# A change to a kernel

A Trainium2 kernel in raw Bass. Each change is traced through the code before it is run; then its result is given, and at the end why.

## The inputs

From the reference program:

~~~python
D_MODEL = 1024
BATCH = 1
SEQ = 128
DEPTH = 1
DEC_BATCH = 1
DEC_SEQ = 512
PAST_LEN = 256
GRID_W = 64
N_HEADS = 8
HEAD_DIM = 64
V_HEAD_DIM = 2 * HEAD_DIM
Q_WIDTH = N_HEADS * 2 * HEAD_DIM
ATTN_WIDTH = N_HEADS * V_HEAD_DIM
ROPE_AXIS_DIM = HEAD_DIM // 2
ROPE_BASE = 10000.0
Q_BLOCK = 128
CHUNK = 128
GMLP_WIDTH = D_MODEL
N_GMLP_GROUPS = 8
GMLP_GROUP_DIM = GMLP_WIDTH // N_GMLP_GROUPS
N_EXPERTS = 16
EC_CAPACITY_FACTOR = 2
D_EXPERT = 2048
IN_WIDTH = 2 * Q_WIDTH + ATTN_WIDTH + 2 * GMLP_WIDTH + 2 * D_MODEL
EPS = 1e-6
kernel_name = "hybrid_diffattn_gmlp_ecmoe_prefix_step"
_drawn_inputs = setup_inputs
def setup_inputs(seed: int = 0) -> dict:
    key = jax.random.key(seed)
    ks = jax.random.split(key, 32)
    f32 = jnp.float32
    nrm = lambda k, shape, s: jax.random.normal(k, shape, f32) * s
    D = D_MODEL
    return {
        'x_prompt': nrm(ks[0], (BATCH, SEQ, D), 1.0),
        'x_sample': nrm(ks[1], (DEC_BATCH, DEC_SEQ, D), 1.0),
        'cache_k': nrm(ks[2], (DEC_BATCH, DEPTH, PAST_LEN, N_HEADS, 2, HEAD_DIM), 1.0),
        'cache_v': nrm(ks[3], (DEC_BATCH, DEPTH, PAST_LEN, N_HEADS, V_HEAD_DIM), 1.0),
        'c': nrm(ks[4], (DEC_BATCH, D), 1.0),
        'c_ctx': nrm(ks[5], (D,), 1.0),
        'w_ada': nrm(ks[6], (DEPTH, D, 6 * D), D ** -0.5),
        'b_ada': nrm(ks[7], (DEPTH, 6 * D), 0.02),
        'norm1_g': 1.0 + nrm(ks[8], (DEPTH, D), 0.02),
        'norm2_g': 1.0 + nrm(ks[9], (DEPTH, D), 0.02),
        'w_in': nrm(ks[10], (DEPTH, D, IN_WIDTH), D ** -0.5),
        'q_norm_g': 1.0 + nrm(ks[11], (DEPTH, HEAD_DIM), 0.02),
        'k_norm_g': 1.0 + nrm(ks[12], (DEPTH, HEAD_DIM), 0.02),
        'lambda_q1': nrm(ks[13], (DEPTH, HEAD_DIM), 0.1),
        'lambda_k1': nrm(ks[14], (DEPTH, HEAD_DIM), 0.1),
        'lambda_q2': nrm(ks[15], (DEPTH, HEAD_DIM), 0.1),
        'lambda_k2': nrm(ks[16], (DEPTH, HEAD_DIM), 0.1),
        'subln_g': 1.0 + nrm(ks[17], (DEPTH, V_HEAD_DIM), 0.02),
        'gmlp_ln_g': 1.0 + nrm(ks[18], (DEPTH, GMLP_WIDTH), 0.02),
        'gmlp_ln_b': nrm(ks[19], (DEPTH, GMLP_WIDTH), 0.02),
        'w_spatial': nrm(ks[20], (DEPTH, N_GMLP_GROUPS, CHUNK, CHUNK), CHUNK ** -0.5),
        'b_spatial': 1.0 + nrm(ks[21], (DEPTH, N_GMLP_GROUPS, CHUNK), 0.02),
        'w_out': nrm(ks[22], (DEPTH, D, D), D ** -0.5),
        'w_router': nrm(ks[23], (DEPTH, D, N_EXPERTS), D ** -0.5),
        'w_gate_e': nrm(ks[24], (DEPTH, N_EXPERTS, D, D_EXPERT), D ** -0.5),
        'w_up_e': nrm(ks[25], (DEPTH, N_EXPERTS, D, D_EXPERT), D ** -0.5),
        'w_down_e': nrm(ks[26], (DEPTH, N_EXPERTS, D_EXPERT, D), D_EXPERT ** -0.5),
    }
def setup_inputs(seed=0):
    import zlib
    import numpy as np
    out = dict(_drawn_inputs(seed))
    spreads = {}
    factors = {'norm1_g': 3.367,
     'norm2_g': 2.952,
     'q_norm_g': 8.0,
     'k_norm_g': 3.112,
     'lambda_q1': 4.781,
     'lambda_k1': 5.044,
     'lambda_q2': 4.768,
     'lambda_k2': 4.994,
     'subln_g': 3.882,
     'gmlp_ln_g': 5.567,
     'gmlp_ln_b': 5.296,
     'b_spatial': 4.607}
    for name, (base, spread) in spreads.items():
        noise = np.random.default_rng([zlib.crc32(name.encode()), seed]).standard_normal(out[name].shape)
        drawn = base * np.exp(spread * noise) if base else spread * noise
        out[name] = __import__('jax').numpy.asarray(drawn.astype(out[name].dtype))
    for name, factor in factors.items():
        out[name] = (out[name] * factor).astype(out[name].dtype)
    return out
~~~

## The kernel

This version passes the check below. Parts that the changes do not touch are left out, as marked.

~~~python
from contextlib import ExitStack
import numpy as np
import concourse.bass as bass
from concourse import mybir
F32 = mybir.dt.float32
F32R = mybir.dt.float32r
U32 = mybir.dt.uint32
ALU = mybir.AluOpType
ACT = mybir.ActivationFunctionType
AX = mybir.AxisListType
P = 128
D = 1024
KT = D // P
LAT = 512
CTX = 128
NL = LAT // P
# ... lines 17 to 23 left out
G = 8
E = 16
FE = 2048
CAP_L = 2 * LAT // E
# ... lines 28 to 32 left out
CW = 512
CK = 4
# ... lines 35 to 60 left out
    before = [m for m in range(n) if RAW_SLOT[m] == RAW_SLOT[n]]
# ... lines 62 to 74 left out
    before = [m for m in SPLIT[:SPLIT_AT[n]] if split_slot(m) == split_slot(n)]
# ... lines 76 to 87 left out
NROWS = 40 + 6 * KT
# ... lines 89 to 117 left out
def unit_groups(u):
    h, t = u // NT, u % NT
    own = groups_a(u - 2) if u >= 2 else []
# ... lines 121 to 143 left out
STRIP = 32
COLS_X = CAP_L + STRIP
PARTS_X = COLS_X // STRIP
QUARTER = D // 4
# ... lines 148 to 151 left out
ORDER = list(range(NT))
PLACE = {t: p for p, t in enumerate(ORDER)}
def second_halves():
    first = ORDER[0]
    steps = [("C", 0), ("N", first, 0), ("W", first, 1), ("X", first, 0), ("X", ORDER[1], 0), ("N", first, 1), ("R", first)]
    for p in range(1, NL):
        t, before = ORDER[p], ORDER[p - 1]
        steps += [("X", before, 1), ("S", before), ("N", t, 0), ("W", t, 1), ("L", before), ("N", t, 1)]
        if p < NL - 1:
            steps += [("P", before), ("R", t), ("X", ORDER[p + 1], 0)]
# ... lines 162 to 176 stand in the diff
GROUP = [range(NL), range(NL, NT)]
def pieces_of(step):
    if step[0] in "WX":
# ... lines 180 to 186 stand in the diff
    before = [p for m, p in enumerate(P2[:n]) if bank2(m) == bank2(n)]
    return before[-1] if before else None
def emptier(p):
    return "act" if p[0] == "X" else "context" if p[0] == "W" and p[1] == NL else "dve"
def emptied_piece2(n):
    who = emptier(P2[n])
    return who, sum(1 for p in P2[:n + 1] if emptier(p) == who)
def constants():
    half = HD // 4
# ... lines 196 to 198 left out
    ang = np.concatenate([row, row, col, col], axis=-1).astype(np.float32)
# ... lines 200 to 204 left out
    rope = np.stack([a.reshape(NT, P, HD).transpose(1, 0, 2) for a in (cos, sin)], axis=1)
    ident = np.eye(P, dtype=np.float32)
# ... lines 207 to 213 left out
    return {"rope": rope.reshape(P, -1), "ident": ident, "hilo": hilo, "pick": pick.reshape(P, -1), "quarter": quarter}
def trunk_program(nc, A, O_y, O_ys, O_k, O_v):
    def scratch(name, shape):
        return nc.dram_tensor(name, shape, F32, kind="Internal").ap()
    q_d, k_d, v_d = (scratch(n, [TOK, D]) for n in ("q_scr", "k_scr", "v_scr"))
    xn_d = [scratch("xn_scr_l", [LAT, D]), scratch("xn_scr_c", [CTX, D])]
# ... lines 220 to 255 left out
    def place(name, shape, dt=F32, offset=None):
        size = 4 * int(np.prod(shape[1:]))
        o = at[0] if offset is None else offset
        assert o + size <= end, (name, o + size - end)
        if offset is None:
            at[0] += (size + 31) // 32 * 32
        return nc.alloc_sbuf_tensor_at(name, list(shape), dt, offset=o)
# ... lines 263 to 270 left out
    ident = place("ident_sb", [P, P])
# ... lines 272 to 296 left out
    WORK = at[0]
# ... lines 298 to 303 left out
    rows = place("rows", [NROWS, P], offset=WORK + 4 * NT * D + 4096)
# ... lines 305 to 339 left out
    assert at[0] <= WORK
    at[0] = WORK + 4 * NT * D
    o_t = place("o_t", [P, NT, D])
# ... lines 343 to 345 left out
    m_hi = place("m_hi", [P, NT, KT, P], F32R, offset=MID)
    m_lo = place("m_lo", [P, NT, KT, P], F32R, offset=MID + 4 * KT * TOK)
    x2 = place("x2", [P, NT, D], offset=WORK)
    xw = place("xw", [P, 2 * CW], offset=WORK + 4 * NT * D)
    p_sq = place("p_sq", [P, D], offset=WORK + 4 * NT * D + 4 * D)
    xn = [place(f"xn{i}", [P, D], offset=WORK + 8 * NT * D + 4 * D * i) for i in range(2)]
    gate1 = place("gate1", [P, 2, D], offset=KEEP)
    h2T = [place(f"h2T{i}", [P, KT, P], offset=WORK + 4 * NT * D + 12 * D + 4 * D * i) for i in range(2)]
    cst = place("cst", [P, 2, E], offset=KEEP + 8 * D)
# ... lines 355 to 359 left out
    older = place("older", [P, E])
    chosen = place("chosen", [P, E])
    assert at[0] <= KEEP + 4 * (5 * NT + 2 * NPAST) * P
    at[0] = KEEP + 4 * (5 * NT + 2 * NPAST) * P + 8 * D
    gate_l = place("gate_l", [2 * E, 2 * CAP_L])
    idx_ul = place("idx_ul", [2 * E, CAP_L], U32)
    idx_fl = place("idx_fl", [2 * E, 2 * CAP_L])
    gate_r = place("gate_r", [2 * E, 2 * CAP_L])
    idx_rl = place("idx_rl", [2 * E, 2 * CAP_L])
    gate_x = place("gate_x", [E, CAP_C])
    gate_sx = place("gate_sx", [E, 4, STRIP])
    idx_ux = place("idx_ux", [E, CAP_C], U32)
# ... lines 372 to 377 stand in the diff
    amp_x = place("amp_x", [P, KT, COLS_X])
    shift_x = place("shift_x", [P, KT, COLS_X])
    gate2_l = place("gate2_l", [P, CW])
    gate2_c = place("gate2_c", [P, CW // 2])
    yeg_l = place("yeg_l", [P, CW])
    yeg_c = place("yeg_c", [P, CW // 2])
    xm = place("xm", [P, KT, COLS_X])
    assert at[0] <= LOW
    at[0] = KEEP
    xe = place("xe", [P, KT, COLS_X])
    hT = place("hT", [P, 3, FE // P, STRIP])
    sg = place("sg", [P, 3, CW])
# ... lines 390 to 395 stand in the diff
    assert at[0] <= WORK - 512
    xg = place("xg", [P, PARTS_X, QUARTER], offset=WORK)
    xt = place("xt", [P, PARTS_X, KT, STRIP], offset=WORK + 4 * COLS_X * KT)
    raw_w = [place(f"raw_w{i}", [P, CK, CW], offset=offset) for i, offset in enumerate((WORK + 4 * 2 * COLS_X * KT, WORK + 4 * NT * D + 12 * D))]
# ... lines 400 to 402 left out
    bank_all = nc.alloc_psum_tensor("banks", [P, 8, CW], F32)
    def bank(i):
        return bank_all[:, i, :]
    with ctx:
        def sem(name):
            return ctx.enter_context(nc.semaphore(name))
        def sems(names):
            return [sem(n) for n in names.split()]
        raw_in = [sem(f"raw_in{i}") for i in range(NRAWE + NOWN)]
        hi_done, lo_done, chunk_read = sems("hi_done lo_done chunk_read")
        dve_self, pool_self = sems("dve_self pool_self")
        rows_in, const_in, lam_in, wsp_in, ln_in, wr_in = sems("rows_in const_in lam_in wsp_in ln_in wr_in")
        x_load = [sem(f"x_load{t}") for t in range(NT)]
        rowsT_done, cols_ready, cond_ready, lam_sums, lam_exps = sems("rowsT_done cols_ready cond_ready lam_sums lam_exps")
        var_ready, log_ready, root_done = sems("var_ready log_ready root_done")
        ssum_ready, xn_ready, amp_ready, h_hi_ready, h_ready, k_hi, k_lo = sems("ssum_ready xn_ready amp_ready h_hi_ready h_ready k_hi k_lo")
        ada_done, m4_ready, conv_done, conv_ready = sems("ada_done m4_ready conv_done conv_ready")
        grow_out = [sem(f"grow_out{i}") for i in range(2)]
        piece_done, piece_out_act, piece_out_dve = sems("piece_done piece_out_act piece_out_dve")
        tab_ready, wspT_done, wspT_ready = sems("tab_ready wspT_done wspT_ready")
        sq_free, rstd_ready, swp_ready, qk_ready = sems("sq_free rstd_ready swp_ready qk_ready")
        qk_out = [sem(f"qk_out{i}") for i in range(2)]
        stage_out = [sem(f"stage_out{i}") for i in range(NSTAGE)]
        stage_mul, zn_pre, zn_ready = sems("stage_mul zn_pre zn_ready")
        qk_in, v_in = sem("qk_in"), [sem(f"v_in{i}") for i in range(2)]
        half_done, gate_out, gate_mul = sems("half_done gate_out gate_mul")
        tr_done, qk_hi = sems("tr_done qk_hi")
        tr_emptied = {"qk": sem("qk_lo"), "a": sem("aT_ready")}
        sc_done, max_done, exp_done = ([sem(f"{n}{i}") for i in range(2)] for n in ("sc_done", "max_done", "exp_done"))
        a_done, pv_done, o_ready, osq_ready, og_ready = sems("a_done pv_done o_ready osq_ready og_ready")
        merged, mhi_ready, gate1_in, x2_first, x2_ready, x2_sq, xn2_ready, x2_out = sems("merged mhi_ready gate1_in x2_first x2_ready x2_sq xn2_ready x2_out")
        xn_out = [sem(f"xn_out{i}") for i in range(2)]
        x2_in = [sem(f"x2_in{t}") for t in range(NT)]
        p2_done, p2_emptied, p2_out_act, p2_out_context, rstd2_ready, wrs_ready, ones_ready = sems("p2_done p2_emptied p2_out_act p2_out_context rstd2_ready wrs_ready ones_ready")
        p2_out = {"dve": p2_emptied, "act": p2_out_act, "context": p2_out_context}
        lgb_ready, lge_ready, aff_ready, top_ready, idx_ready, idxg_ready = sems("lgb_ready lge_ready aff_ready top_ready idx_ready idxg_ready")
# ... lines 439 to 444 stand in the diff
        block = ctx.enter_context(nc.Block(no_gpsimd_drain=True))
        def qk_parts(h, first, ps):
            p = h % 2
            if first < 4:
# ... lines 449 to 455 left out
        def wait_read(eng, n):
            b = n // 2
            kind, j = BLOCKS[b]
            if kind == "wo":
                eng.wait_ge(p2_done, P2.index(("W", ORDER[-1] if j else NT - 1, j)) + 1)
# ... lines 461 to 467 left out
        def wait_emptied(eng, step):
            who, count = emptied_piece2(P2.index(step))
            eng.wait_ge(p2_out[who], count)
        @block.sync
        def _(sp):
# ... lines 473 to 487 left out
            for i, name in enumerate(["lambda_q1", "lambda_k1", "lambda_q2", "lambda_k2"]):
                sp.dma_start(lamv[:, i, :], A[name].broadcast_to([P, HD])).then_inc(lam_in, 16)
            sp.dma_start(g_sub[:, :], A["subln_g"].broadcast_to([P, VD])).then_inc(lam_in, 16)
            for i, name in enumerate(["q_norm_g", "k_norm_g"]):
                sp.dma_start(tab[:, i, :, :, :].rearrange("p a t d -> p (a t d)"), A["rope"]).then_inc(lam_in, 16)
                sp.dma_start(gain[:, i, :], A[name].broadcast_to([P, HD])).then_inc(lam_in, 16)
            sp.dma_start(w_sp[:, :, :], A["w_spatial"].rearrange("z g p q -> p (z g) q")).then_inc(wsp_in, 16)
            sp.dma_start(w_r[:, :, :], A["w_router"].rearrange("z (k p) e -> p (z k) e", p=P)).then_inc(wr_in, 16)
# ... lines 496 to 529 left out
            for i in range(2):
                sp.dma_start(gate1[:, i, :], gate_d[i, 0:1, :].broadcast_to([P, D])).then_inc(gate1_in, 16)
# ... lines 532 to 541 left out
            def store_tile(t):
# ... lines 543 to 546 left out
                sp.dma_start(xn_d[0][t * P:(t + 1) * P, :] if t < NL else xn_d[1], xn[p % 2][:, :]).then_inc(xn_out[p % 2], 16)
# ... lines 548 to 551 left out
            sp.wait_ge(p2_done, P2.index(("W", NL, 0)) + 1)
            for i in range(4, 8):
                load_expert(i)
            sp.wait_ge(p2_done, P2.index(("W", NL, 1)) + 1)
            for i in range(8, NEX - 3):
                load_expert(i)
            store_tile(NL)
# ... lines 559 to 565 stand in the diff
                c = slice(CW // 2 * i, CW // 2 * i + CW // 2)
                sp.dma_start(gate2_c[STRIP * i:STRIP * i + STRIP, :], gate_d[1, 1:2, c].broadcast_to([STRIP, CW // 2])).then_inc(gate2_in, 16)
            def expert_loads(e, odd, last):
                for i in range(EC):
                    j = i + NEX
# ... lines 571 to 573 left out
                    if not isinstance(e, int):
                        sp.lower_val(src.offset * 4)
# ... lines 576 to 583 left out
        def _(act):
# ... lines 585 to 596 left out
            for i, name in enumerate(["c", "c_ctx", "norm1_g", "norm2_g"]):
                v = A[name]
                flat = v.rearrange("(k p) -> k p", p=P) if len(v.shape) == 1 else v.rearrange("z (k p) -> (z k) p", p=P)
                act.dma_start(rows[8 * i:8 * i + 8, :], flat).then_inc(rows_in, 16)
            act.dma_start(rows[32:40, :], A["b_spatial"].rearrange("z g p -> (z g) p")).then_inc(rows_in, 16)
            act.dma_start(rows[40:NROWS, :], A["b_ada"].rearrange("z (k p) -> (z k) p", p=P)).then_inc(rows_in, 16)
            act.dma_start(ident[:, :], A["ident"]).then_inc(rows_in, 16)
            def take_ada(a):
# ... lines 605 to 608 left out
                nc.scalar.activation(m4[:, i % 2, :], bank(ada_bank(a)), ACT.Copy).then_inc(m4_ready, 1)
# ... lines 610 to 624 left out
            def first_hi(k):
                n = 2 * FIRST_K
                act.wait_ge(raw_in[RAW_SLOT[n]], raw_count(n))
                nc.scalar.activation(w_hi[:, split_slot(n), k], raw_slot(RAW_SLOT[n])[:, k], ACT.Copy).then_inc(*((k_hi, 1) if k < CK - 1 else (hi_done, 1)))
# ... lines 629 to 632 left out
            act.dma_start(hilo[:, :], A["hilo"]).then_inc(const_in, 16)
            act.dma_start(pick[:, :, :].rearrange("p a b -> p (a b)"), A["pick"]).then_inc(const_in, 16)
            act.dma_start(b12[:, :], A["b_ada"].rearrange("z (a n) -> (z a) n", n=CW)).then_inc(const_in, 16)
            act.dma_start(quarter[:, :], A["quarter"]).then_inc(quarter_in, 16)
# ... lines 637 to 726 left out
            def gate(m):
# ... lines 728 to 730 left out
                nc.scalar.activation(gate_s[:, m % NT, :], bank(6 + m % 2), ACT.Tanh, scale=0.5).then_inc(gate_out, 1)
# ... lines 732 to 751 left out
            for u in range(NU):
                own, qk = unit_groups(u)
# ... lines 754 to 782 left out
            for what, t, *half in STEPS:
# ... lines 784 to 815 left out
                elif what == "D":
                    act.wait_ge(p2_done, P2.index(("W", ORDER[-1], 1)) + 1)
                    for out, src in ((amp_x, amp2[:, :, :]), (shift_x, mcol[:, 2, :, :])):
                        nc.scalar.activation(out[:, :, 0:CAP_L], src[:, :, 0:1].broadcast_to([P, KT, CAP_L]), ACT.Copy).then_inc(ampx_ready, 1)
                        nc.scalar.activation(out[:, :, CAP_L:COLS_X], src[:, :, 1:2].broadcast_to([P, KT, STRIP]), ACT.Copy).then_inc(ampx_ready, 1)
                elif what == "X":
# ... lines 822 to 824 left out
                    if PLACE[t] >= 2 and half == 0:
                        act.wait_ge(p2_done, P2.index(("L", ORDER[PLACE[t] - 2], 0)) + 1)
# ... lines 827 to 834 left out
            def expert(e):
                act.wait_ge(chunk_read, e * EC + KT)
                for part in PARTS:
                    nc.scalar.activation(sg[:, part, :], bank(part), ACT.Silu).then_inc(sg_ready, 1)
# ... lines 839 to 842 left out
        def _(dve):
# ... lines 844 to 874 left out
            nc.vector.tensor_copy(cols[:, :], bank(7)[:, 0:NROWS]).then_inc(cols_ready, 1)
            def conv(a):
                i = ADA_AT[a]
                dve.wait_ge(conv_done, i + 1)
                if a in GATES:
# ... lines 880 to 882 left out
                    nc.vector.tensor_scalar(grow[:, g % 2, :], bank(7)[0:2, :], 0.5 if g < 2 else 1.0, None, ALU.mult).then_inc(conv_ready, 1)
                else:
                    bias = cols[:, 40 + 4 * a:44 + 4 * a].unsqueeze(2).broadcast_to([P, 4, 2])
                    nc.vector.tensor_tensor(mcol[:, VEC[a], 4 * (a % 2):4 * (a % 2) + 4, :], bank(7)[:, 0:8].rearrange("p (k c) -> p k c", c=2),
                                            bias, ALU.add).then_inc(conv_ready, 1)
# ... lines 888 to 899 left out
            def qk_first():
                n = pending[0]
                dve.wait_ge(piece_out_act, emptied_before(PIECE_AT[n, NT - 1] + 1, "act"))
                nc.vector.tensor_reduce(var[:, 0:8 * NT], qk_sq[:, :, :].rearrange("p t (s d) -> p (t s) d", d=HD), axis=AX.X,
                                        op=ALU.add).then_inc(sq_free, 1)
                dve.wait_ge(sq_free, i_qk[0] + 1)
                nc.vector.tensor_scalar(var[:, 0:8 * NT], var[:, 0:8 * NT], 1.0 / HD, EPS, ALU.mult, ALU.add).then_inc(var_ready, 1)
            def qk_rest():
# ... lines 908 to 918 left out
                nc.vector.tensor_tensor(qk_raw[i % 2][:, :, :], qk_raw[i % 2][:, :, :], qk_swp[i % 2][:, :, :], ALU.add).then_inc(qk_ready, 1)
# ... lines 920 to 927 left out
            def normed(tiles):
                t0, t1 = tiles[0], tiles[-1] + 1
                dve.wait_ge(ssum_ready, t1)
                nc.vector.tensor_scalar(var[:, t0:t1], newton[:, t0:t1], 1.0 / D, EPS, ALU.mult, ALU.add).then_inc(var_ready, 1)
# ... lines 932 to 945 left out
            def first_lo(k):
                n = 2 * FIRST_K
                dve.wait_ge(*((k_hi, k + 1) if k < CK - 1 else (hi_done, 1)))
                nc.vector.tensor_tensor(w_lo[:, split_slot(n), k], raw_slot(RAW_SLOT[n])[:, k], w_hi[:, split_slot(n), k],
                                        ALU.subtract).then_inc(*((k_lo, 1) if k < CK - 1 else (lo_done, 1)))
# ... lines 951 to 953 left out
            amplitude(amp1, 1, 16, 0, CK).then_inc(amp_ready, 1)
# ... lines 955 to 962 left out
            amplitude(amp1, 1, 16, CK, KT).then_inc(amp_ready, 1)
# ... lines 964 to 971 left out
            def spatial(i):
                dve.wait_ge(wspT_done, i + 1)
                nc.vector.tensor_copy(wspT[:, 4 * i:4 * i + 4, :].rearrange("p g q -> p (g q)"), bank(6)[:, :]).then_inc(wspT_ready, 1)
# ... lines 975 to 977 left out
            nc.vector.tensor_reduce(lam[:, 0:2], lamv[:, :, :].rearrange("p (a b) d -> p a b d", b=2)[:, :, 0, :], axis=AX.X,
                                    op=ALU.add).then_inc(lam_sums, 1)
            spatial(0)
            for b in range(FIRST_K, FIRST_B):
# ... lines 982 to 1007 left out
                if (kind, j) == ("v", 1):
# ... lines 1009 to 1011 left out
                    nc.vector.tensor_scalar(var[:, 0:NT], mv[:, :, 1], EPS, None, ALU.add).then_inc(var_ready, 1)
# ... lines 1013 to 1036 left out
                if b == SPATIAL_AFTER:
                    for i in range(2 * NT):
# ... lines 1039 to 1043 left out
                        nc.vector.tensor_tensor(w, bank(n % RING).rearrange("p (g c) -> p g c", c=P), bias, ALU.add).then_inc(piece_out_dve, 1)
                    dve.wait_ge(piece_out_dve, emptied_before(PIECE_AT["sp", 2 * NT - 1] + 1, "dve"))
            link(amplitude(amp2, 3, 24, 0, KT))
            def combine(u):
# ... lines 1048 to 1054 left out
                nc.vector.scalar_tensor_tensor(out=p_0[:, p, 0:nk], in0=p_1[:, p, 0:nk], scalar=rin[:, 1:2], in1=p_0[:, p, 0:nk],
                                               op0=ALU.mult, op1=ALU.add).then_inc(a_done, 1)
            def gated(m):
# ... lines 1058 to 1063 left out
                nc.vector.scalar_tensor_tensor(out=w, in0=gate_s[:, t, :], scalar=1.0, in1=w, op0=ALU.add, op1=ALU.mult).then_inc(gate_mul, 1)
            def router_weights():
# ... lines 1066 to 1069 left out
                nc.vector.tensor_reduce(cpart[:, :, :], w_rc[:, :, :, :].rearrange("p c k e -> p c e k"), axis=AX.X, op=ALU.add).then_inc(wrs_ready, 1)
# ... lines 1071 to 1086 left out
            def heads_ask(first, last):
                c = slice(first * H, last * H)
                dve.wait_ge(osq_ready, NU - NT + last)
                nc.vector.tensor_scalar(var[:, c], var[:, c], 1.0 / VD, EPS, ALU.mult, ALU.add).then_inc(var_ready, 1)
# ... lines 1091 to 1094 left out
            for u in range(NU):
                own, qk = unit_groups(u)
# ... lines 1097 to 1099 left out
                for s in range(2):
# ... lines 1101 to 1103 left out
                    link(nc.vector.tensor_reduce(nb, src, axis=AX.X, op=ALU.max))
# ... lines 1105 to 1121 left out
            def again(a):
                return a.unsqueeze(1).broadcast_to([2 * E, 2, CAP_L])
            def piece2(step):
                n = P2.index(step)
                dve.wait_ge(p2_done, n + 1)
                return bank(bank2(n))
            def output_half(t, half):
                if t == 0 and half == 0:
                    dve.wait_ge(gate1_in, 32)
                dve.wait_ge(x2_in[t], 16)
                ps = piece2(("W", t, half))
                c = slice(half * CW, (half + 1) * CW)
                s = (t + half) % 2
                own = xw[:, s * CW:s * CW + CW]
# ... lines 1136 to 1156 stand in the diff
                dve.wait_ge(xmc_done, 1)
                nc.vector.tensor_tensor(xe[:, :, own], xm[:, :, own], shift_x[:, :, own], ALU.add).then_inc(xec_ready, 1)
            for what, t, *half in STEPS:
                if what == "C":
                    nc.vector.memset(gate_sx[:, :, :], 0.0)
# ... lines 1162 to 1164 left out
                elif what == "M":
# ... lines 1166 to 1168 left out
                    link(nc.vector.scalar_tensor_tensor(out=w, in0=gate_s[:, t, :], scalar=1.0, in1=w, op0=ALU.add, op1=ALU.mult))
                    for h in range(H):
                        c = slice(h * VD, (h + 1) * VD)
                        last = nc.vector.scalar_tensor_tensor(out=o_t[:, t, c], in0=o_t[:, t, c], scalar=rstd[:, t * H + h:t * H + h + 1],
                                                              in1=ob[:, t, c], op0=ALU.mult, op1=ALU.add)
# ... lines 1174 to 1178 left out
                elif what == "T":
                    for half in range(2):
                        ps = piece2((what, t, half))
                        dve.wait_ge(mhi_ready, 2 * t + half + 1)
                        c = slice(4 * half, 4 * half + 4)
                        nc.vector.tensor_tensor(m_lo[:, t, c, :], ps.rearrange("p (k t) -> p k t", k=4), m_hi[:, t, c, :],
                                                ALU.subtract).then_inc(p2_emptied, 1)
                elif what == "W":
                    if t < NL:
                        output_half(t, half[0])
                elif what == "V":
                    output_half(NL, t)
# ... lines 1191 to 1197 stand in the diff
                    dve.wait_ge(x2_sq, SQUARES.index((t, half[0])) + 1)
                    part = newton[:, 24 + t:25 + t]
                    if half[0] == 0:
                        link(nc.vector.tensor_scalar(part, newton[:, 8 + t:9 + t], 1.0 / D, EPS, ALU.mult, ALU.add))
                    else:
                        nc.vector.tensor_scalar(var[:, t:t + 1], newton[:, 16 + t:17 + t], 1.0 / D, part, ALU.mult, ALU.add).then_inc(var_ready, 1)
                elif what == "R":
                    finish_rsqrt(1, t, (rstd2_ready, PLACE[t] + 1))
                elif what == "L":
                    g = LG_PLACE[t]
                    nc.vector.scalar_tensor_tensor(out=lg[:, g, :], in0=piece2((what, t, 0))[:, 0:E], scalar=rstd[:, t:t + 1], in1=cst[:, int(t == NL), :],
                                                   op0=ALU.mult, op1=ALU.add).then_inc(p2_emptied, 1)
                    wait_emptied(dve, (what, t, 0))
                    link(nc.vector.tensor_reduce(rst[:, g, 2:3], lg[:, g, :], axis=AX.X, op=ALU.max))
                    nc.vector.tensor_scalar(rst[:, g, 0:1], rst[:, g, 2:3], -1.0, None, ALU.mult).then_inc(lgb_ready, 1)
                elif what == "U":
                    group = GROUP[t]
                    g, n = slice(group[0], group[-1] + 1), len(group)
# ... lines 1216 to 1218 left out
                elif what == "A":
# ... lines 1220 to 1225 left out
                elif what == "K":
                    latent = t < CAP_L // 8
                    rnd = t if latent else t - CAP_L // 8
                    rounds, aff, gates, places = (CAP_L // 8, affL, gate_l, idx_ul) if latent else (CAP_C // 8, affC, gate_x, idx_ux)
                    c = slice(8 * rnd, 8 * rnd + 8)
# ... lines 1231 to 1235 left out
                    elif latent:
                        nc.vector.tensor_copy(gate_l[:, CAP_L:], gate_l[:, 0:CAP_L])
                        nc.vector.tensor_copy(twice(gate_r), again(gate_l[:, 0:CAP_L][:, ::-1])).then_inc(top_ready, 1)
# ... lines 1239 to 1248 left out
                elif what == "J" and t == 0:
                    ps = piece2((what, t, 0))
                    gate_a, gate_b = ps[:, 0:E], ps[:, 3 * E:4 * E]
                    link(nc.vector.tensor_copy(older[:, :], gate_b))
                    link(nc.vector.tensor_tensor(chosen[:, :], gate_a, older[:, :], ALU.is_ge))
                    nc.vector.tensor_scalar(others[:, :], chosen[:, :], -1.0, 1.0, ALU.mult, ALU.add)
                    nc.vector.tensor_tensor(gate_l2[:, :], gate_a, older[:, :], ALU.max).then_inc(p2_emptied, 1)
                    wait_emptied(dve, (what, t, 0))
                elif what == "J":
                    ps = piece2((what, t, 0))
                    idx_a, idx_b = ps[:, 0:E], ps[:, 3 * E:4 * E]
                    nc.vector.tensor_tensor(chosen[:, :], idx_a, chosen[:, :], ALU.mult)
# ... lines 1261 to 1266 stand in the diff
                    last.then_inc(p2_emptied, 1)
                elif what == "F":
                    ps = piece2(("F", 0, 0))
                    nc.vector.tensor_scalar(idx_g[2][:, :], ps[:, 0:E], 4.0, quarter[:, 0:1], ALU.mult, ALU.add).then_inc(idxg_ready, 1)
                    for i in range(4):
                        nc.vector.tensor_scalar(idx_c[i][:, :], ps[0:CAP_C, 0:E], 4.0, float(i), ALU.mult, ALU.add)
                    nc.vector.tensor_copy(gate_c4[:, :], ps[:, E:2 * E]).then_inc(p2_emptied, 1)
                elif what == "G":
                    dve.wait_ge(quarter_in, 16)
                    ps = piece2(("G", 0, 0))
                    nc.vector.tensor_scalar(idx_g[0][:, :], ps[:, 0:E], 4.0, quarter[:, 0:1], ALU.mult, ALU.add).then_inc(idxg_ready, 1)
                    nc.vector.tensor_scalar(idx_g[1][:, :], ps[:, E:2 * E], 4.0, quarter[:, 0:1], ALU.mult, ALU.add).then_inc(p2_emptied, 1)
            wait_emptied(dve, P2[-1])
            def col(a, x):
                return a[:, x:x + 1] if isinstance(x, int) else a[:, bass.ds(x, 1)]
            def gated_output(e, first, last):
# ... lines 1283 to 1291 left out
                nc.vector.scalar_tensor_tensor(out=yeg_c[:, :], in0=bank(7)[:, 0:CW // 2], scalar=col(gate_c4, e), in1=gate2_c[:, :],
# ... lines 1293 to 1295 left out
                nc.vector.scalar_tensor_tensor(out=yeg_l[:, :], in0=bank(6), scalar=col(gate_l2, e), in1=gate2_l[:, :],
                                               op0=ALU.mult, op1=ALU.mult).then_inc(yeg_ready, 1)
            def expert(e, first, last):
                for n, part in enumerate(PARTS):
# ... lines 1300 to 1304 left out
                    in_turn = lambda a: a.rearrange("p (f j a) -> p f a j", j=STRIP, a=2)
                    nc.vector.tensor_tensor(hid[:, part, :].rearrange("p (f a j) -> p f a j", j=STRIP, a=2), in_turn(bank(3 + part)),
                                            in_turn(sg[:, part, :]), ALU.mult).then_inc(hid_ready, 1)
                    if n != 1:
                        dve.wait_ge(hid_ready, e * 3 + (n + 1))
                        parts = slice(2, 3) if part == 2 else slice(0, 2)
                        nc.vector.transpose(hT[:, parts, :, :].rearrange("p a f t -> p (a f t)"),
# ... lines 1312 to 1318 stand in the diff
                expert(e, False, False)
            expert(E - 1, False, True)
        @block.gpsimd
        def _(pool):
            for p in range(2 * NT):
# ... lines 1324 to 1359 left out
            for b in range(4, FIRST_B):
# ... lines 1361 to 1370 left out
                if (kind, j) == ("zv", 0):
# ... lines 1372 to 1374 left out
                    pool.dma_start(ln_g[:, :], A["gmlp_ln_g"].broadcast_to([P, D])).then_inc(ln_in, 16)
                    pool.dma_start(ln_b[:, :], A["gmlp_ln_b"].broadcast_to([P, D])).then_inc(ln_in, 16)
                if kind == "v":
                    for t in range(NT):
                        if j == 1:
                            pool.wait_ge(zn_pre, t + 1)
                            nc.gpsimd.tensor_tensor(ob[:, t, :], ob[:, t, :], ln_b[:, :], ALU.add).then_inc(zn_ready, 1)
# ... lines 1382 to 1386 left out
            pool.wait_ge(conv_ready, 12)
            nc.gpsimd.memset(ones[:, :], 1.0).then_inc(ones_ready, 1)
            for u in range(NU):
                h, t = u // NT, u % NT
                pool.wait_ge(o_ready, u + 1)
# ... lines 1392 to 1399 stand in the diff
                    pool.indirect_dma_start(xg[:, g, :], None, xn_quarter[g // (PARTS_X - 1)], bass.IndirectOffsetOnAxis(ap=idx_g[g][:, e:e + 1], axis=0)).then_inc(xg_in, 16)
            def scatter(e):
                pool.wait_ge(yeg_ready, 2 * e + 1)
                if e >= 1:
                    pool.wait_ge(yc_added, 64 * e)
                for i in range(4):
                    pool.indirect_dma_start(y_quarter, bass.IndirectOffsetOnAxis(ap=idx_c[i][:, e:e + 1], axis=0),
                                            yeg_c[STRIP * i:STRIP * i + CAP_C, :], None, compute_op=ALU.add).then_inc(yc_added, 16)
# ... lines 1408 to 1410 left out
                pool.indirect_dma_start(y_half, bass.IndirectOffsetOnAxis(ap=idx_l[:, e:e + 1], axis=0), yeg_l[:, :], None,
                                        compute_op=ALU.add).then_inc(yl_added, 16)
            pool.wait_ge(merged, NT)
            for g in range(2):
                nc.gpsimd.tensor_copy(spread[:, g, :].rearrange("p (q t) -> p q t", q=4),
                                      ident[:, STRIP * g:STRIP * g + STRIP].unsqueeze(1).broadcast_to([P, 4, STRIP])).then_inc(spread_ready, 1)
# ... lines 1417 to 1425 stand in the diff
            wait_emptied(pool, ("F", 0, 0))
            gather(0, range(PARTS_X - 1, PARTS_X))
            for e in range(E):
                if e + 1 < E:
                    gather(e + 1, range(PARTS_X))
# ... lines 1431 to 1434 left out
        def _(pe):
# ... lines 1436 to 1439 left out
            def piece(n):
# ... lines 1441 to 1448 left out
                return bank(piece_bank(n))
            def ada_half(a, half):
# ... lines 1451 to 1453 left out
                out = bank(ada_bank(a))
                n = 2 * BLOCKS.index(("ada", a)) + half
                pe.wait_ge(raw_in[RAW_SLOT[n]], raw_count(n))
                for k in range(CK):
# ... lines 1458 to 1483 left out
            nc.tensor.transpose(bank(7)[:, 0:NROWS], rows[:, :], ident[0:NROWS, 0:NROWS]).then_inc(rowsT_done, 1)
            pe.wait_ge(cond_ready, 1)
            def meanwhile(count, b):
                for _ in range(count):
                    nc.tensor.transpose(bank(b)[:, 0:P], ident[:, :], ident[:, :])
            def first_products(kk, tiles):
                n = 2 * FIRST_K + kk // CK
                if tiles[0] == 0:
                    pe.wait_ge(*((k_lo, kk + 1) if kk < CK - 1 else (lo_done, kk // CK + 1)))
# ... lines 1493 to 1650 left out
            for u in range(NU):
                own, qk = unit_groups(u)
# ... lines 1653 to 1668 left out
            def piece2(step):
                n = P2.index(step)
# ... lines 1671 to 1673 left out
                return bank(bank2(n))
            def finished(step, last):
                assert P2[made[0]] == step, (made[0], step)
                made[0] += 1
                last.then_inc(p2_done, 1)
            def output_part(step, first, last_k):
                _, t, j = step
                b = FIRST_WO + j
                if first == 0:
                    piece2(step)
                ps = bank(bank2(P2.index(step)))
                for kk in range(first, last_k):
                    n, k = 2 * b + kk // CK, kk % CK
                    if j == 0 and k == 0:
                        wait_emptied(pe, ("T", t, kk // CK))
                    if t == (ORDER[0] if j else 0) and k == 0:
                        pe.wait_ge(lo_done, SPLIT_AT[n] + 1)
                    last = split3(ps, m_hi[:, t, kk, :], m_lo[:, t, kk, :], w_hi[:, split_slot(n), k, :],
                                  w_lo[:, split_slot(n), k, :], kk == 0, kk == KT - 1)
                if last_k == KT:
                    finished(step, last)
            for s in range(2):
                pe.wait_ge(exp_done[s], NU)
# ... lines 1697 to 1703 stand in the diff
                        ps = piece2((what, t, half))
                        for i in range(4):
                            k = 4 * half + i
# ... lines 1707 to 1713 stand in the diff
                        pe.wait_ge(x2_first, t + 1)
                    else:
                        pe.wait_ge(x2_ready, PLACE[t] + 1)
                    ps = piece2((what, t, half))
                    for i in range(4):
                        k = 4 * half + i
                        last = nc.tensor.transpose(ps[:, i * P:(i + 1) * P], x2[:, t, k * P:(k + 1) * P], ident[:, :])
                    finished((what, t, half), last)
                elif what == "L":
# ... lines 1723 to 1725 left out
                    for k in range(KT):
                        if k % 4 == 0:
                            wait_emptied(pe, ("X", t, k // 4))
# ... lines 1729 to 1736 left out
                elif what == "A":
                    pe.wait_ge(aff_ready, t + 1)
                    ps = piece2((what, t, 0))
                    if t == 0:
                        for i in range(2):
                            last = nc.tensor.transpose(ps[0:2 * E, i * P:(i + 1) * P], lg[:, 2 * i:2 * i + 2, :].rearrange("p a e -> p (a e)"), ident[:, :])
                    else:
                        last = nc.tensor.transpose(ps[0:E, 0:P], lg[:, NL, :], ident[:, :])
                    finished((what, t, 0), last)
                elif what == "J":
                    if t == 0:
                        meanwhile(MEANWHILE["J"], 7)
# ... lines 1749 to 1751 left out
                    nc.tensor.transpose(ps[:, 0:2 * E], a[:, :], ident[0:2 * E, 0:2 * E])
                    last = nc.tensor.transpose(ps[:, 2 * E:4 * E], b[:, :], ident[0:2 * E, 0:2 * E])
                    finished((what, t, 0), last)
                elif what == "F":
                    pe.wait_ge(idx_ready, 1)
                    ps = piece2((what, t, 0))
# ... lines 1758 to 1763 stand in the diff
                    ps = piece2((what, t, 0))
                    for g in range(2):
                        last = nc.tensor.matmul(ps[:, g * E:(g + 1) * E], spread[:, g, :], older[:, :], start=True, stop=True)
                    finished((what, t, 0), last)
            late = [("A", 1), ("F", 0)]
# ... lines 1769 to 1775 stand in the diff
                for i in range(4):
                    done = nc.tensor.matmul(out(i), left(i), right(i), start=first, stop=last)
                return done
            def strip(b, i, width):
                return bank(b)[STRIP * i:STRIP * i + STRIP, 0:width]
            def hidden_part(b, part, k, w):
                squares = w.rearrange("p (f s j) -> p s f j", s=4, j=2 * STRIP)
                return in_strips(lambda i: strip(b + part, i, CW).rearrange("p (f j) -> p f j", j=2 * STRIP),
                                 lambda i: xe[:, k, STRIP * part:STRIP * part + STRIP], lambda i: squares[:, i], k == 0, k == KT - 1)
# ... lines 1785 to 1790 left out
            def down_rows(odd, f):
                return expert_buffer(odd, ES + f // 2)[:, D * (f % 2):D * (f % 2) + D]
            def first_gate():
                for i in range(KT):
                    if i in (0, 4):
                        pe.wait_ge(xe_ready, i // 4 + 1)
                    if i == 1:
                        stage_step(("A", 1))
                    if i == 4:
                        stage_step(("F", 0))
# ... lines 1801 to 1806 left out
            def expert(e, odd, first, last_e):
                if first:
                    first_gate()
                for i in range(KT if first else 0, ES):
                    if not first and i == 0:
                        pe.wait_ge(xe_ready, e * 2 + 2)
# ... lines 1813 to 1863 left out
~~~

## The check

Each version is built for the chip and then run in the instruction-level simulator with its race detector on. The run must end, and the outputs must be finite and agree with the reference within bounds. A version can fail by a data race, a semaphore race, a deadlock, NaN or inf, wrong values, a read of memory that it has not written, or a refusal by the build. The simulator fills memory that was never written with NaN and refuses most reads of bytes that still belong to an earlier tile. The race detector takes semaphore waits and drains, with what follows from them, as order. Queue order serves between TensorE's matmuls and transposes, except in the row-tile case below; on another engine it does not order a compute instruction's write after an earlier compute instruction's read, whatever the distance. It also counts as data races, when nothing orders them, two engines on one PSUM bank and 32-partition quadrant, reads included; two matmuls from different row tiles of one tiling mode into one bank and quadrant; and two Pool instructions in which different Q7 cores both read or both write the same 16 partitions, the cores being counted from each operand's start partition. A wait on an engine's compute instruction covers its earlier compute instructions. Most reads of SBUF or PSUM bytes last written under another tensor's name are refused, padding included.

## Change 1, to the kernel above

~~~diff
--- before.py
+++ after.py
@@ -162,15 +162,16 @@
     last = ORDER[NL - 1]
     return steps + [("X", last, 1), ("R", last), ("P", before), ("L", last), ("P", last), ("U", 0), ("A", 0), ("S", last)]
 def context_behind():
-    steps = [("W", NL, 0), ("W", NL, 1), ("D", 0)] + [("K", i) for i in range(CAP_L // 8)] + [("J", 0), ("J", 1), ("G", 0)]
-    steps += [("V", 0), ("V", 1), ("N", NL, 0), ("X", NL, 0), ("N", NL, 1), ("X", NL, 1), ("R", NL), ("S", NL), ("L", NL), ("P", NL)]
-    return steps + [("E", 0), ("U", 1), ("A", 1), ("K", CAP_L // 8), ("K", CAP_L // 8 + 1), ("F", 0), ("E", 1)]
+    steps = [("W", NL, 0), ("W", NL, 1), ("D", 0)] + [("K", i) for i in range(CAP_L // 8)] + [("J", 0), ("J", 1)]
+    steps += [("V", 0), ("V", 1), ("N", NL, 0), ("X", NL, 0), ("N", NL, 1), ("X", NL, 1), ("R", NL), ("S", NL), ("E", 0), ("L", NL), ("P", NL), ("G", 0)]
+    return steps + [("U", 1), ("A", 1), ("K", CAP_L // 8), ("K", CAP_L // 8 + 1), ("F", 0), ("E", 1)]
 STEPS = [("M", 0), ("T", 0), ("O", 0), ("Q", 0), ("B", 0), ("Q", 1), ("M", 1), ("W", 0, 0), ("T", 1), ("H", 0), ("M", 2), ("T", 2), ("M", 3), ("W", 1, 0), ("T", 3), ("M", 4),
          ("W", 2, 0), ("T", 4), ("B", 1), ("W", 3, 0), ("B", 2)] + second_halves() + context_behind()
 BEFORE = {("T", 2): ("W", 1, 0), ("T", 3): ("W", 2, 0), ("T", 4): ("W", 3, 0), ("A", 0): ("W", NL, 0)}
 BEFORE.update({("X", ORDER[p - 1], 1): ("W", ORDER[p], 1) for p in range(1, NL)})
 SQUARES = [step[1:] for step in STEPS if step[0] == "N"]
 MEANWHILE = {"J": 16, "E": 8}
+AHEAD_OF_A = 1
 EARLY_TILES = 1
 ROUTER_UNIT = 5
 LG_PLACE = [0, 2, 1, 3, 4]
@@ -180,7 +181,8 @@
         return [step]
     return [(step[0], step[1], i) for i in range({"C": 1, "T": 2, "L": 1, "A": 1, "J": 1, "F": 1, "G": 1}.get(step[0], 0))]
 P2 = [p for step in STEPS for p in pieces_of(step)]
-P2_BANK = {("L", NL, 0): 5, ("A", 1, 0): 6, ("F", 0, 0): 7}
+P2_BANK = {("L", NL, 0): 5, ("G", 0, 0): 3, ("A", 1, 0): 6, ("F", 0, 0): 4}
+ROW_BANK = 7
 def bank2(n):
     return P2_BANK.get(P2[n], n % RING)
 def before_on_bank2(n):
@@ -372,6 +374,7 @@
     idx_fx = place("idx_fx", [E, CAP_C])
     idx_sx = place("idx_sx", [E, 4, STRIP])
     assert at[0] <= WORK - 512
+    xrow = place("xrow", [CAP_L, D], offset=WORK)
     spread = place("spread", [P, 2, P], offset=WORK - 4 * NT * CW + 1024)
     at[0] = MID
     raw_x = place("raw_x", [P, NRAWX, CK, CW])
@@ -390,6 +393,7 @@
     hid = place("hid", [P, 3, CW])
     idx_g = [place(f"idx_g{g}", [P, E], U32) for g in range(PARTS_X)]
     idx_l = place("idx_l", [P, E], U32)
+    idx_row = place("idx_row", [CAP_L, E], U32)
     idx_c = [place(f"idx_c{i}", [CAP_C, E], U32) for i in range(4)]
     gate_l2 = place("gate_l2", [P, E])
     gate_c4 = place("gate_c4", [P, E])
@@ -439,6 +443,7 @@
         ampx_ready, xg_in, xt_done, xm_done = sems("ampx_ready xg_in xt_done xm_done")
         quarter_in, older_ready, spread_ready = sems("quarter_in older_ready spread_ready")
         xtc_done, xmc_done, xec_ready, x2c_out = sems("xtc_done xmc_done xec_ready x2c_out")
+        xrow_in, xrow_done, xrow_mul, row_ready = sems("xrow_in xrow_done xrow_mul row_ready")
         xe_ready, sg_ready, up_done, hid_ready, ht_ready = sems("xe_ready sg_ready up_done hid_ready ht_ready")
         yeg_ready, gate2_in = sems("yeg_ready gate2_in")
         context_done, latent_done, yl_added, yc_added = sems("context_done latent_done yl_added yc_added")
@@ -559,7 +564,7 @@
             sp.wait_ge(p2_done, P2.index(("L", NL, 0)) + 1)
             for i in range(NEX - 3, NEX):
                 load_expert(i)
-            sp.wait_ge(xg_in, 16 * (PARTS_X - 1))
+            sp.wait_ge(xrow_in, 16)
             for i in range(2):
                 sp.dma_start(gate2_l[CAP_L * i:CAP_L * i + CAP_L, :], gate_d[0, 1:2, CW * i:CW * i + CW].broadcast_to([CAP_L, CW])).then_inc(gate2_in, 16)
             for i in range(4):
@@ -1136,21 +1141,27 @@
                 nc.vector.tensor_tensor(own, ps, gate1[:, int(t == NL), c], ALU.mult).then_inc(p2_emptied if t < NL else p2_out_context, 1)
                 wait_emptied(dve, ("W", t, half))
                 nc.vector.tensor_tensor(x2[:, t, c], x2[:, t, c], own, ALU.add).then_inc((x2_first, x2_ready)[half], 1)
-            def tokens_modulated(e, half, groups):
+            def tokens_modulated(e, half):
                 if half == 0:
-                    dve.wait_ge(xg_in, e * (16 * PARTS_X) + 16 * groups[-1] + 16)
+                    dve.wait_ge(xg_in, e * (16 * PARTS_X) - 16 * (PARTS_X - 1) + 16 * PARTS_X)
                 c = slice(half * 4 * STRIP, (half + 1) * 4 * STRIP)
                 k = slice(4 * half, 4 * half + 4)
-                g, own = slice(groups[0], groups[-1] + 1), slice(STRIP * groups[0], STRIP * groups[-1] + STRIP)
-                nc.vector.transpose(xt[:, g, k, :].rearrange("p g k t -> p g (k t)"), xg[:, g, c]).then_inc(xt_done, 1)
-                dve.wait_ge(xt_done, e * 2 + (half + 1))
-                parts = lambda a: a[:, k, own].rearrange("p k (g t) -> p k g t", t=STRIP)
-                nc.vector.tensor_tensor(parts(xm), xt[:, g, k, :].rearrange("p g k t -> p k g t"), parts(amp_x), ALU.mult).then_inc(xm_done, 1)
-                dve.wait_ge(xm_done, e * 2 + (half + 1))
+                nc.vector.transpose(xt[:, :, k, :].rearrange("p g k t -> p g (k t)"), xg[:, :, c]).then_inc(xt_done, 1)
+                dve.wait_ge(xt_done, e * 2 + (half - 1))
+                parts = lambda a: a[:, k, :].rearrange("p k (g t) -> p k g t", t=STRIP)
+                nc.vector.tensor_tensor(parts(xm), xt[:, :, k, :].rearrange("p g k t -> p k g t"), parts(amp_x), ALU.mult).then_inc(xm_done, 1)
+                dve.wait_ge(xm_done, e * 2 + (half - 1))
+                nc.vector.tensor_tensor(xe[:, k, :], xm[:, k, :], shift_x[:, k, :], ALU.add).then_inc(xe_ready, 1)
+            def first_latents_modulated(half):
+                k, own = slice(4 * half, 4 * half + 4), slice(0, CAP_L)
+                dve.wait_ge(xrow_done, half + 1)
+                rows = bank(ROW_BANK).rearrange("p (k t) -> p k t", k=KT)
+                nc.vector.tensor_tensor(xm[:, k, own], rows[:, k, :], amp_x[:, k, own], ALU.mult).then_inc(xrow_mul, 1)
+                dve.wait_ge(xrow_mul, half + 1)
                 nc.vector.tensor_tensor(xe[:, k, own], xm[:, k, own], shift_x[:, k, own], ALU.add).then_inc(xe_ready, 1)
             def first_context_modulated():
                 g, own = PARTS_X - 1, slice(CAP_L, COLS_X)
-                dve.wait_ge(xg_in, 16 * PARTS_X)
+                dve.wait_ge(xg_in, 16)
                 nc.vector.transpose(xt[:, g, :, :].rearrange("p k t -> p (k t)"), xg[:, g, :]).then_inc(xtc_done, 1)
                 dve.wait_ge(xtc_done, 1)
                 nc.vector.tensor_tensor(xm[:, :, own], xt[:, g, :, :], amp_x[:, :, own], ALU.mult).then_inc(xmc_done, 1)
@@ -1191,7 +1202,7 @@
                 elif what == "E" and t == 0:
                     dve.wait_ge(ampx_ready, 4)
                     for half in range(2):
-                        tokens_modulated(0, half, range(PARTS_X - 1))
+                        first_latents_modulated(half)
                 elif what == "E":
                     first_context_modulated()
                 elif what == "N":
@@ -1261,6 +1272,7 @@
                     link(nc.vector.scalar_tensor_tensor(out=others[:, :], in0=idx_b, scalar=float(LAT // 2), in1=others[:, :], op0=ALU.add, op1=ALU.mult))
                     nc.vector.tensor_tensor(older[:, :], chosen[:, :], others[:, :], ALU.add).then_inc(older_ready, 1)
                     dve.wait_ge(older_ready, 1)
+                    nc.vector.tensor_copy(idx_row[:, :], older[0:CAP_L, :]).then_inc(row_ready, 1)
                     for i in range(2):
                         rows = slice(CAP_L * i, CAP_L * i + CAP_L)
                         last = nc.vector.tensor_scalar(idx_l[rows, :], older[rows, :], 2.0, float(i), ALU.mult, ALU.add)
@@ -1312,7 +1324,7 @@
                                             hid[:, parts, :].rearrange("p a n -> p (a n)")).then_inc(ht_ready, 1)
                 if not last:
                     for half in range(2):
-                        tokens_modulated(e + 1, half, range(PARTS_X))
+                        tokens_modulated(e + 1, half)
                 gated_output(e, first, last)
             expert(0, True, False)
             with dve.Fori(1, E - 1) as e:
@@ -1392,8 +1404,8 @@
                 w = o_t[:, t, h * P:(h + 1) * P]
                 nc.gpsimd.tensor_tensor(w, w, g_sub[:, :], ALU.mult).then_inc(og_ready, 1)
             def gather(e, groups):
-                if e >= 1:
-                    pool.wait_ge(xt_done, 2 * e)
+                if e >= 2:
+                    pool.wait_ge(xt_done, 2 * e - 2)
                 if e == 1:
                     pool.wait_ge(xtc_done, 1)
                 for g in groups:
@@ -1417,9 +1429,9 @@
             for i in range(2):
                 pool.wait_ge(xn_out[i], 16 * (NL // 2))
             pool.wait_ge(x2_out, 16 * NL)
+            pool.wait_ge(row_ready, 1)
+            pool.indirect_dma_start(xrow[:, :], None, xn_d[0], bass.IndirectOffsetOnAxis(ap=idx_row[:, 0:1], axis=0)).then_inc(xrow_in, 16)
             pool.wait_ge(idxg_ready, 1)
-            wait_emptied(pool, ("G", 0, 0))
-            gather(0, range(PARTS_X - 1))
             pool.wait_ge(xn_out[PLACE[NL] % 2], 16 * (NL // 2 + 1))
             pool.wait_ge(x2c_out, 16)
             pool.wait_ge(idxg_ready, 2)
@@ -1697,7 +1709,7 @@
             def stage_step(step):
                 what, t, *half = step
                 if step in BEFORE:
-                    output_part(BEFORE[step], 0, CK)
+                    output_part(BEFORE[step], 0, AHEAD_OF_A if what == "A" else CK)
                 if what == "T":
                     pe.wait_ge(merged, t + 1)
                     for half in range(2):
@@ -1707,7 +1719,7 @@
                             last = nc.tensor.transpose(ps[:, i * P:(i + 1) * P], o_t[:, t, k * P:(k + 1) * P], ident[:, :])
                         finished((what, t, half), last)
                 elif what == "W":
-                    output_part(step, CK if step in BEFORE.values() else 0, KT)
+                    output_part(step, AHEAD_OF_A if step == BEFORE["A", 0] else CK if step in BEFORE.values() else 0, KT)
                 elif what == "X":
                     half = half[0]
                     if half == 0:
@@ -1758,6 +1770,16 @@
                     nc.tensor.transpose(ps[:, 0:E], idx_sx[:, :, :].rearrange("e a t -> e (a t)"), ident[0:E, 0:E])
                     last = nc.tensor.transpose(ps[:, E:2 * E], gate_sx[:, :, :].rearrange("e a t -> e (a t)"), ident[0:E, 0:E])
                     finished((what, t, 0), last)
+                elif what == "E" and t == 0:
+                    meanwhile(MEANWHILE["E"], ROW_BANK)
+                    pe.wait_ge(xrow_in, 16)
+                    for k in range(KT):
+                        for i in range(4):
+                            c = QUARTER * i + STRIP * k
+                            last = nc.tensor.matmul(bank(ROW_BANK)[STRIP * i:STRIP * i + STRIP, CAP_L * k:CAP_L * k + CAP_L], xrow[:, c:c + STRIP],
+                                                    ident[0:CAP_L, 0:CAP_L], start=True, stop=True)
+                        if k % 4 == 3:
+                            last.then_inc(xrow_done, 1)
                 elif what == "G":
                     pe.wait_ge(spread_ready, 2)
                     pe.wait_ge(older_ready, 1)
@@ -1769,7 +1791,6 @@
             for step in STEPS:
                 if step not in late:
                     stage_step(step)
-            meanwhile(MEANWHILE["E"], 7)
             for step in (("X", NL, 1), ("W", NL, 1), ("G", 0, 0)):
                 wait_emptied(pe, step)
             def in_strips(out, left, right, first, last):
~~~

### Trace

1. The diff, hunk by hunk.
 - STEPS: `("G", 0)` moves behind `("P", NL)`; `("E", 0)` moves ahead of `("L", NL)`. `AHEAD_OF_A = 1` is new.
 - Banks: G gets 3, F moves from 7 to 4, `ROW_BANK = 7`.
 - SBUF: `xrow` [64, 1024] at WORK; `idx_row` [64, 16] U32.
 - Semaphores: `xrow_in`, `xrow_done`, `xrow_mul`, `row_ready`.
 - Sync: the wait before the gate2 loads becomes `xrow_in` 16.
 - DVE: `tokens_modulated` takes all three groups with new counts; `first_latents_modulated` is new and reads bank 7; the context wait becomes `xg_in` 16; J 1 writes `idx_row`.
 - Pool: gather counts change; one row gather replaces the two quarter gathers of expert 0.
 - PE: `AHEAD_OF_A` splits the W piece; E 0 does 32 matmuls into bank 7; the late `meanwhile` on bank 7 goes into E 0.

2. Constants. CAP_L = 2*512/16 = 64, COLS_X = 96, PARTS_X = 3, QUARTER = 256, KT = 8.

3. Do the `xg_in` counts agree? Pool now posts 16 for `gather(0, range(2, 3))`, then 48 per expert. The DVE wait for expert 1 is 48 - 32 + 48 = 64 = 16 + 48. For expert 2 it is 112, and for expert 15 it is 736 = 16 + 15*48. Nothing but the context gather can supply the first 16, because `gather(1, ...)` stands behind it and waits for `xtc_done` 1, which DVE raises only after its wait of 16. The counts close.

4. `xt_done`: is `half - 1` a slip? Expert 0 no longer increments it. Expert 1 half 0 makes it 1, and the wait is 2 + 0 - 1 = 1. Half 1 makes it 2, and the wait is 2. Expert 15 gives 29 and 30. `xm_done` is the same. Pool's `gather(2)` waits for 2*2 - 2 = 2, which means both transposes of expert 1; `gather(15)` waits for 28. `xe_ready` still receives two from the latents of expert 0, so PE's `e * 2 + 2` holds.

5. `xrow` bytes: WORK to WORK+4096 on 64 partitions. It covers x2 tile 0, all 3072 bytes of `xg`, and 1024 bytes of `xt` (group 0).
 Is x2 tile 0 finished before the gather? Pool waits for `x2_out` 16*NL, both `xn_out`, and `row_ready`. DVE raises `row_ready` behind J 1, whose `p2_done` wait covers PE's earlier X transposes, and behind the N steps' `x2_sq` waits. That closes it.
 Does the context gather, which writes `xg[:, 2, :]` at WORK+2048, clobber `xrow` columns 512 to 767 while PE reads them? `wait_emptied(pool, ("F", 0, 0))` precedes it; DVE empties F after PE's F transposes, and PE issues F in `first_gate`, behind E 0. The wait on a PE instruction covers earlier ones. It is ordered.
 DVE's first write of `xt` group 0 comes at expert 1, behind its own `xrow_done` 2. PE reads `xrow` as last written under that name.

6. `idx_row` is written by DVE at J 1 after `dve.wait_ge(older_ready, 1)` and read by the DMA after `row_ready` 1. It converts fp32 integers to U32, as `idx_l` does. Laid out from KEEP: xe 3072, hT 6144, sg 6144, hid 6144, idx_g 192 and idx_l 64 put it at KEEP+21760, 64 bytes long. Lines around the list are left out, but the growth is 64 bytes.
 `xe` is now written earlier: it lies on KEEP to KEEP+3072, inside `gate1[:, 0, :]`. V uses `gate1[:, 1, :]` at KEEP+4096, and the latent halves precede V on DVE. `cst`, which L NL still needs, is at KEEP+8192, clear of it.

7. Does the reordering deadlock? Pool needs `row_ready` (J 1 on DVE) and then issues the row gather. PE at E 0 waits for `xrow_in`; DVE at E 0 waits for `xrow_done`. Afterwards PE does L and G, DVE raises `idxg_ready`, and Pool continues to the context gather. Sync's wait on L NL needs only PE past E 0. No cycle appears. G's removed Pool wait for `idx_g[1]` is covered by the later F wait, since DVE's F emptying follows G's increment and both count on `p2_emptied`.

8. `AHEAD_OF_A`: W (NL, 0) does kk 0 before A 0 and kk 1 to 7 afterwards. `start` comes from kk == 0 and the `("T", t, kk // CK)` waits fire at kk 0 and kk 4. Both parts use one bank; DVE reads it only after `p2_done`.

9. E 0 on PE: the operands. `xrow[:, c:c + STRIP]` is K = 64, M = 32; `ident[0:CAP_L, 0:CAP_L]` is K = 64, N = 64. The output is bank 7, partitions 32i to 32i+31, columns 64k to 64k+63. All start at row 0, so no different row tiles arise. Each is a single matmul with start, so another group's cleared bits do no harm, as the Trainium skill states that `first_mm` clears bits and not data. Column 256i + 32k + j of `xrow` lands on partition 32i + j, the same layout as the quarter transposes gave. Columns 0 to 511 fill one 2 KiB bank exactly.

10. E 0 across engines. PE runs k = 0, 1, 2, 3, and at k = 3 executes `last.then_inc(xrow_done, 1)`. It goes on at once to k = 4, 5, 6, 7: four matmuls each into bank 7, quadrants 0 to 3, columns 256 to 511. No wait stands between k = 3 and k = 4.
 DVE, half 0: `dve.wait_ge(xrow_done, half + 1)` is a wait for 1. Then `tensor_tensor(xm[:, k, own], rows[:, k, :], ...)` with k = 0 to 3 reads `bank(ROW_BANK)` columns 0 to 255 on all 128 partitions.
 Are the columns being disjoint enough? The Trainium skill's PSUM page states that a collision is by bank and 32-partition quadrant, that TensorE writing while VectorE reads is one, and that disjoint columns of the bank still collide. The check counts the same.

11. Does anything else order the two? DVE's wait of 1 covers PE up to k = 3 only. For the other direction, PE would have to wait on something after DVE's read, such as `xrow_mul` or `xe_ready`; the E 0 branch has only `pe.wait_ge(xrow_in, 16)` ahead of all 32 matmuls. The next PE wait on `xe_ready` is in `first_gate`, behind k = 7. DVE's `xrow_done` 2 wait follows the half 0 read. So the k = 4 to 7 writes and the half 0 read are unordered on every schedule, and in time DVE starts while 16 matmuls remain.

12. Remaining banks: F on 4 and G on 3 are taken over by the up products. PE waits for G to be emptied before the experts; the lines that guard bank 4 are left out. The half 1 read follows all PE writes of E 0.

13. Weighing. The counts, gather ordering and layout of the new path close. The one certain fault is the first half's read of bank 7 against PE's second-half writes in the same four quadrants. It is met at E 0, before any expert runs, and does not depend on timing for an order-based detector. The forecast is a data race by PSUM bank conflict.

Verdict before the run: it fails with a data race (chance of passing: 5 in 100).

### Result

The version failed with a data race.

~~~text
PsumBankConflict: PSUM bank conflict (core 0): DVE READ(banks) and the earlier PE WRITE(banks) both use PSUM bank 7, partitions 0-31, and nothing orders them: the earlier instruction is PE instruction #3257 and engine DVE is only synchronized with PE instructions through #3244.
Prior Instruction I-8134 :  PE Matmult out=[dt.float32@banks_set+4032:[[4096, 32], [1, 64]]] in=[dt.float32@ident_sb_58_set:[[128, 64], [1, 64]], dt.float32@xrow_148_set+224:[[1024, 64], [1, 32]]] start_tensor_calc=True stop_tensor_calc=True tile_size=(64, 32) tile_position=(0, 0) 
Current Instruction I-3362 : DVE TensorTensor wait:S[xrow_done]>=1 out=[dt.float32@xm_157_set:[[768, 128], [96, 4], [1, 64]]] in=[dt.float32@banks_set+3584:[[4096, 128], [1, 256]], dt.float32@amp_x_151_set:[[768, 128], [96, 4], [1, 64]]] op=AluOpType.mult  update:S[xrow_mul]++1
~~~

## Trying a fix

Steps 10 and 11 found it: `xrow_done` 1 covers PE through #3244 (k = 3, i = 3), while #3257, at `banks` 4032 and `xrow` 224, is k = 7, i = 0. DVE's half 0 read of bank 7 must follow all 32 matmuls, so both halves wait for 2.

~~~diff
--- before.py
+++ after.py
@@ -1155,5 +1155,5 @@
             def first_latents_modulated(half):
                 k, own = slice(4 * half, 4 * half + 4), slice(0, CAP_L)
-                dve.wait_ge(xrow_done, half + 1)
+                dve.wait_ge(xrow_done, 2)
                 rows = bank(ROW_BANK).rearrange("p (k t) -> p k t", k=KT)
                 nc.vector.tensor_tensor(xm[:, k, own], rows[:, k, :], amp_x[:, k, own], ALU.mult).then_inc(xrow_mul, 1)
~~~

The second `xrow_done` increment sits on the last matmul of k = 7, so a wait for 2 puts both DVE reads behind every PE write of E 0. PE waits for nothing from DVE inside that branch, so no cycle arises. Later writes to bank 7 stand behind `xe_ready`. The remaining risk is a second fault in left-out lines: the guards of banks 3 and 4, or bytes that `xm` or `xe` now take earlier. Chance of passing: 80 in 100.

The patched version passed the check.

The patched version passed; it was not run on a chip. The wait for 2 cures the fault and gives up the hand-over in halves. "must follow all 32 matmuls" is too strong: `pe.wait_ge(xrow_mul, 1)` ahead of k = 4 would put DVE's first read before the last 16. "Later writes to bank 7 stand behind `xe_ready`" rests on left-out lines.

## Why change 1 failed

The deciding rule is printed in the check and on the PSUM page of the Trainium skill: TensorE and VectorE may not use one PSUM bank and 32-partition quadrant unordered, even in disjoint columns.

Before the change the latents of expert 0 came through `xg` and a DVE transpose in SBUF, so DVE read no PSUM bank for them.

A chip would be harmed if the two overlap in time: the skill measured `PSUM_COLLISION`, status 1004 and mostly wrong read data. This kernel on a chip: not run.

The trace in hindsight. Steps 10 and 11 decided it, and the message confirms both the bank and the missing order.

Recounted, and it holds: 16 matmuls stand behind the first `xrow_done` increment in step 11.

Step 12 left the guard on bank 4 to unseen lines, and step 11's "in time DVE starts while 16 matmuls remain" was a timing guess. The patched version keeps the gather counts, the `xrow` overlay, the step order and G and F on banks 3 and 4, so those doubts are settled for the check.

To carry over. When a PSUM result is handed to another engine in halves, check that the producer's next half goes to another bank or quadrant, or that one side waits for the other; disjoint columns of one bank do not separate them.
